# Scheduling the SSD, normalisation and pooling slices one per slot beside the attention units of the mixer

A Trainium2 kernel in raw Bass, reviewed for correctness before it was run.

## The reference

~~~python
import math
import jax
import jax.numpy as jnp
from jax import lax
import numpy as np
D_MODEL = 1024
BATCH = 1
SEQ = 512
DEPTH = 2
GRID_W = 64
CTX_LEN = 256
EPS = 1e-6
SSD_HEADS = 6
SSD_HEAD_DIM = 64
SSD_INNER = SSD_HEADS * SSD_HEAD_DIM
SSD_GROUPS = 2
SSD_STATE = 128
SSD_CONV = 4
SSD_CHUNK = 128
XBC_DIM = SSD_INNER + 2 * SSD_GROUPS * SSD_STATE
MLA_HEADS = 6
Q_LORA = 256
KV_LORA = 256
QK_NOPE = 64
QK_ROPE = 32
V_HEAD = 64
QK_DIM = QK_NOPE + QK_ROPE
MLA_OUT = MLA_HEADS * V_HEAD
ROPE_THETA = 10000.0
ROPE_PAIRS = QK_ROPE // 4
Q_BLOCK = 128
POOL_WINDOWS = (2, 4, 8, 16)
POOL_GROUPS = len(POOL_WINDOWS)
POOL_GROUP_DIM = 64
POOL_DIM = POOL_GROUPS * POOL_GROUP_DIM
MIX_DIM = SSD_INNER + MLA_OUT + POOL_DIM
D_FF = 4 * D_MODEL
OFF_Z = 0
OFF_XBC = OFF_Z + SSD_INNER
OFF_DT = OFF_XBC + XBC_DIM
OFF_QA = OFF_DT + 2 * SSD_HEADS
OFF_KVA = OFF_QA + Q_LORA
OFF_KROPE = OFF_KVA + KV_LORA
OFF_POOL = OFF_KROPE + QK_ROPE
IN_COLS = OFF_POOL + POOL_DIM
kernel_name = "hybrid_ssd_mla_pool_diffusion_block"
def rmsnorm(u, w):
    uf = u.astype(jnp.float32)
    y = uf * lax.rsqrt(jnp.mean(uf * uf, axis=-1, keepdims=True) + EPS)
    return (y * w.astype(jnp.float32)).astype(u.dtype)
def adaln(cond, mod_w, mod_b):
    m = jax.nn.silu(cond) @ mod_w + mod_b
    return jnp.split(m[..., None, :], 6, axis=-1)
def modulate(h, shift, scale):
    return h * (1.0 + scale) + shift
def squared_relu_mlp(h, w1, w2):
    return jnp.square(jax.nn.relu(h @ w1)) @ w2
def axial_rope_tables(n):
    rows = n // GRID_W
    row = jnp.repeat(jnp.arange(rows, dtype=jnp.float32), GRID_W)
    col = jnp.tile(jnp.arange(GRID_W, dtype=jnp.float32), rows)
    inv_freq = ROPE_THETA ** (-jnp.arange(ROPE_PAIRS, dtype=jnp.float32) / ROPE_PAIRS)
    ang = jnp.stack([row[:, None] * inv_freq, col[:, None] * inv_freq], axis=1)
    return jnp.cos(ang), jnp.sin(ang)
def apply_axial_rope(u, cos, sin):
    shp = u.shape
    ur = u.astype(jnp.float32).reshape(shp[:-1] + (2, 2, ROPE_PAIRS))
    u1, u2 = ur[..., 0, :], ur[..., 1, :]
    bshape = (shp[1],) + (1,) * (u.ndim - 3) + (2, ROPE_PAIRS)
    cos = cos.reshape(bshape)
    sin = sin.reshape(bshape)
    out = jnp.stack([u1 * cos - u2 * sin, u2 * cos + u1 * sin], axis=-2)
    return out.reshape(shp).astype(u.dtype)
def depthwise_conv_centred(u, w, b):
    k = w.shape[0]
    out = lax.conv_general_dilated(u, w[:, None, :].astype(u.dtype), (1,), [((k - 1) // 2, k // 2)],
                                   dimension_numbers=('NWC', 'WIO', 'NWC'),
                                   feature_group_count=u.shape[-1])
    return out + b
def ssd_inputs(proj, conv_w, conv_b, dt_bias):
    bsz, n = proj.shape[:2]
    z = proj[..., OFF_Z:OFF_XBC]
    xbc = jax.nn.silu(depthwise_conv_centred(proj[..., OFF_XBC:OFF_DT], conv_w, conv_b))
    xs = xbc[..., :SSD_INNER].reshape(bsz, n, SSD_HEADS, SSD_HEAD_DIM)
    bm = xbc[..., SSD_INNER:SSD_INNER + SSD_GROUPS * SSD_STATE].reshape(bsz, n, SSD_GROUPS, SSD_STATE)
    cm = xbc[..., SSD_INNER + SSD_GROUPS * SSD_STATE:].reshape(bsz, n, SSD_GROUPS, SSD_STATE)
    dt_raw = proj[..., OFF_DT:OFF_QA].astype(jnp.float32).reshape(bsz, n, 2, SSD_HEADS)
    dt = jax.nn.softplus(dt_raw + dt_bias.astype(jnp.float32))
    return z, xs, bm, cm, dt
def segsum_exp(a):
    l = a.shape[-1]
    cs = jnp.cumsum(a, axis=-1)
    diff = cs[..., :, None] - cs[..., None, :]
    mask = jnp.tril(jnp.ones((l, l), dtype=bool))
    return jnp.exp(jnp.where(mask, diff, -jnp.inf))
def ssd_chunked_scan(xs, dt, a, b_mat, c_mat, h0):
    f32 = jnp.float32
    bsz, n = xs.shape[:2]
    nc = n // SSD_CHUNK
    r = SSD_HEADS // SSD_GROUPS
    dt = dt.astype(f32)
    x = (xs.astype(f32) * dt[..., None]).reshape(bsz, nc, SSD_CHUNK, SSD_GROUPS, r, SSD_HEAD_DIM)
    adt = jnp.moveaxis((dt * a.astype(f32)).reshape(bsz, nc, SSD_CHUNK, SSD_GROUPS, r), 2, -1)
    bm = b_mat.astype(f32).reshape(bsz, nc, SSD_CHUNK, SSD_GROUPS, SSD_STATE)
    cm = c_mat.astype(f32).reshape(bsz, nc, SSD_CHUNK, SSD_GROUPS, SSD_STATE)
    a_cs = jnp.cumsum(adt, axis=-1)
    l_mat = segsum_exp(adt)
    cb = jnp.einsum('bclgn,bcsgn->bcgls', cm, bm)
    y_diag = jnp.einsum('bcgrls,bcsgrp->bclgrp', cb[:, :, :, None] * l_mat, x)
    decay_to_end = jnp.exp(a_cs[..., -1:] - a_cs)
    chunk_states = jnp.einsum('bclgn,bcgrl,bclgrp->bcgrpn', bm, decay_to_end, x)
    chunk_decay = jnp.exp(a_cs[..., -1])
    def carry_step(h, inp):
        s_c, d_c = inp
        return h * d_c[..., None, None] + s_c, h
    h_init = h0.astype(f32).reshape(bsz, SSD_GROUPS, r, SSD_HEAD_DIM, SSD_STATE)
    h_last, h_in = lax.scan(carry_step, h_init,
                            (jnp.moveaxis(chunk_states, 1, 0), jnp.moveaxis(chunk_decay, 1, 0)))
    h_in = jnp.moveaxis(h_in, 0, 1)
    y_off = jnp.einsum('bclgn,bcgrpn,bcgrl->bclgrp', cm, h_in, jnp.exp(a_cs))
    y = (y_diag + y_off).reshape(bsz, n, SSD_HEADS, SSD_HEAD_DIM)
    return y, h_last.reshape(bsz, SSD_HEADS, SSD_HEAD_DIM, SSD_STATE)
def ssd_bidirectional(xs, bm, cm, dt, a, h0_fwd, h0_bwd):
    flip = lambda t: jnp.flip(t, axis=1)
    y_f, h_f = ssd_chunked_scan(xs, dt[:, :, 0], a[0], bm, cm, h0_fwd)
    y_b, h_b = ssd_chunked_scan(flip(xs), flip(dt[:, :, 1]), a[1], flip(bm), flip(cm), h0_bwd)
    return y_f + flip(y_b), h_f, h_b
def ssd_output(y, xs, z, d_skip, norm_w):
    bsz, n = y.shape[:2]
    y = y + xs.astype(jnp.float32) * d_skip.astype(jnp.float32)[:, None]
    g = (y.reshape(bsz, n, SSD_INNER) * jax.nn.silu(z.astype(jnp.float32)))
    g = g.reshape(bsz, n, SSD_GROUPS, SSD_INNER // SSD_GROUPS)
    g = g * lax.rsqrt(jnp.mean(g * g, axis=-1, keepdims=True) + EPS)
    return (g.reshape(bsz, n, SSD_INNER) * norm_w.astype(jnp.float32)).astype(z.dtype)
def mla_qkv(proj, q_a_norm_w, w_q_b, kv_a_norm_w, w_kv_b, rope):
    bsz, n = proj.shape[:2]
    cq = rmsnorm(proj[..., OFF_QA:OFF_KVA], q_a_norm_w)
    q = (cq @ w_q_b).reshape(bsz, n, MLA_HEADS, QK_DIM)
    ckv = rmsnorm(proj[..., OFF_KVA:OFF_KROPE], kv_a_norm_w)
    k_rope = proj[..., OFF_KROPE:OFF_POOL]
    kv = (ckv @ w_kv_b).reshape(bsz, n, MLA_HEADS, QK_NOPE + V_HEAD)
    k_nope, v = kv[..., :QK_NOPE], kv[..., QK_NOPE:]
    q_nope, q_rope = q[..., :QK_NOPE], q[..., QK_NOPE:]
    if rope is not None:
        cos, sin = rope
        q_rope = apply_axial_rope(q_rope, cos, sin)
        k_rope = apply_axial_rope(k_rope, cos, sin)
    q = jnp.concatenate([q_nope, q_rope], axis=-1)
    k = jnp.concatenate([k_nope, jnp.broadcast_to(k_rope[:, :, None, :], (bsz, n, MLA_HEADS, QK_ROPE))], axis=-1)
    return q, k, v
def attend(q, k, v):
    s = jnp.einsum('bqhd,bkhd->bhqk', q, k, preferred_element_type=jnp.float32) * (QK_DIM ** -0.5)
    p = jax.nn.softmax(s, axis=-1).astype(v.dtype)
    return jnp.einsum('bhqk,bkhd->bqhd', p, v)
def attend_blocked(q, k, v):
    bsz, n, h, dq = q.shape
    qb = jnp.moveaxis(q.reshape(bsz, n // Q_BLOCK, Q_BLOCK, h, dq), 1, 0)
    out = lax.map(lambda qi: attend(qi, k, v), qb)
    return jnp.moveaxis(out, 0, 1).reshape(bsz, n, h, v.shape[-1])
def multiscale_pool(u, pool_w, pool_scale):
    bsz, n, _ = u.shape
    uf = u.astype(jnp.float32)
    cs = jnp.pad(jnp.cumsum(uf, axis=1), ((0, 0), (1, 0), (0, 0)))
    t = jnp.arange(n)
    outs = []
    for gi, w in enumerate(POOL_WINDOWS):
        sl = slice(gi * POOL_GROUP_DIM, (gi + 1) * POOL_GROUP_DIM)
        lo = jnp.clip(t - w // 2, 0, n)
        hi = jnp.clip(t + w - w // 2, 0, n)
        csg = cs[..., sl]
        mean = (jnp.take(csg, hi, axis=1) - jnp.take(csg, lo, axis=1)) / (hi - lo).astype(jnp.float32)[:, None]
        outs.append(mean - uf[..., sl])
    d = jnp.stack(outs, axis=2)
    y = jnp.einsum('blgc,gcd->blgd', d, pool_w.astype(jnp.float32)).reshape(bsz, n, POOL_DIM)
    return (y * pool_scale.astype(jnp.float32)).astype(u.dtype)
def hybrid_layer(x, ctx, c, c_ctx, rope, mod_w, mod_b, norm1_w, norm2_w, w_in, conv_w, conv_b,
                 dt_bias, a_log, ssd_d, ssd_norm_w, q_a_norm_w, w_q_b, kv_a_norm_w, w_kv_b,
                 pool_w, pool_scale, w_out, w_mlp1, w_mlp2, update_ctx):
    bsz, n, _ = x.shape
    m = ctx.shape[1]
    sh1, sc1, g1, sh2, sc2, g2 = adaln(c, mod_w, mod_b)
    csh1, csc1, cg1, csh2, csc2, cg2 = adaln(c_ctx, mod_w, mod_b)
    px = modulate(rmsnorm(x, norm1_w), sh1, sc1) @ w_in
    pc = modulate(rmsnorm(ctx, norm1_w), csh1, csc1) @ w_in
    a = -jnp.exp(a_log.astype(jnp.float32))
    zc, xsc, bmc, cmc, dtc = ssd_inputs(pc, conv_w, conv_b, dt_bias)
    zx, xsx, bmx, cmx, dtx = ssd_inputs(px, conv_w, conv_b, dt_bias)
    h_zero = jnp.zeros((bsz, SSD_HEADS, SSD_HEAD_DIM, SSD_STATE), jnp.float32)
    yc, hf_ctx, hb_ctx = ssd_bidirectional(xsc, bmc, cmc, dtc, a, h_zero, h_zero)
    yx, _, _ = ssd_bidirectional(xsx, bmx, cmx, dtx, a, hf_ctx, hb_ctx)
    ssd_x = ssd_output(yx, xsx, zx, ssd_d, ssd_norm_w)
    qc, kc, vc = mla_qkv(pc, q_a_norm_w, w_q_b, kv_a_norm_w, w_kv_b, None)
    qx, kx, vx = mla_qkv(px, q_a_norm_w, w_q_b, kv_a_norm_w, w_kv_b, rope)
    attn_x = attend_blocked(qx, jnp.concatenate([kx, kc], axis=1), jnp.concatenate([vx, vc], axis=1))
    pool_x = multiscale_pool(px[..., OFF_POOL:], pool_w, pool_scale)
    mix_x = jnp.concatenate([ssd_x, attn_x.reshape(bsz, n, MLA_OUT), pool_x], axis=-1) @ w_out
    x = x + g1 * mix_x
    x = x + g2 * squared_relu_mlp(modulate(rmsnorm(x, norm2_w), sh2, sc2), w_mlp1, w_mlp2)
    if update_ctx:
        ssd_c = ssd_output(yc, xsc, zc, ssd_d, ssd_norm_w)
        attn_c = attend(qc, kc, vc).reshape(bsz, m, MLA_OUT)
        pool_c = multiscale_pool(pc[..., OFF_POOL:], pool_w, pool_scale)
        mix_c = jnp.concatenate([ssd_c, attn_c, pool_c], axis=-1) @ w_out
        ctx = ctx + cg1 * mix_c
        ctx = ctx + cg2 * squared_relu_mlp(modulate(rmsnorm(ctx, norm2_w), csh2, csc2), w_mlp1, w_mlp2)
    return x, ctx
def setup_inputs(seed: int = 0) -> dict:
    key = jax.random.key(seed)
    ks = jax.random.split(key, 32)
    f32 = jnp.float32
    def nrm(k, shape, scale):
        return jax.random.normal(k, shape, f32) * scale
    def gain(k, shape):
        return 1.0 + 0.02 * jax.random.normal(k, shape, f32)
    dt0 = jnp.exp(jax.random.uniform(ks[11], (DEPTH, 2, SSD_HEADS), f32, math.log(1e-3), math.log(1e-1)))
    return {
        "x": nrm(ks[0], (BATCH, SEQ, D_MODEL), 1.0),
        "c": nrm(ks[1], (BATCH, D_MODEL), 1.0),
        "ctx": nrm(ks[2], (BATCH, CTX_LEN, D_MODEL), 1.0),
        "c_ctx": nrm(ks[3], (D_MODEL,), 1.0),
        "mod_w": nrm(ks[4], (DEPTH, D_MODEL, 6 * D_MODEL), 0.5 * D_MODEL ** -0.5),
        "mod_b": nrm(ks[5], (DEPTH, 6 * D_MODEL), 0.01),
        "norm1_w": gain(ks[6], (DEPTH, D_MODEL)),
        "norm2_w": gain(ks[7], (DEPTH, D_MODEL)),
        "w_in": nrm(ks[8], (DEPTH, D_MODEL, IN_COLS), D_MODEL ** -0.5),
        "conv_w": nrm(ks[9], (DEPTH, SSD_CONV, XBC_DIM), SSD_CONV ** -0.5),
        "conv_b": nrm(ks[10], (DEPTH, XBC_DIM), 0.01),
        "dt_bias": dt0 + jnp.log(-jnp.expm1(-dt0)),
        "a_log": jnp.log(jax.random.uniform(ks[12], (DEPTH, 2, SSD_HEADS), f32, 1.0, 16.0)),
        "ssd_d": 1.0 + 0.1 * jax.random.normal(ks[13], (DEPTH, SSD_HEADS), f32),
        "ssd_norm_w": gain(ks[14], (DEPTH, SSD_INNER)),
        "q_a_norm_w": gain(ks[15], (DEPTH, Q_LORA)),
        "w_q_b": nrm(ks[16], (DEPTH, Q_LORA, MLA_HEADS * QK_DIM), Q_LORA ** -0.5),
        "kv_a_norm_w": gain(ks[17], (DEPTH, KV_LORA)),
        "w_kv_b": nrm(ks[18], (DEPTH, KV_LORA, MLA_HEADS * (QK_NOPE + V_HEAD)), KV_LORA ** -0.5),
        "pool_w": nrm(ks[19], (DEPTH, POOL_GROUPS, POOL_GROUP_DIM, POOL_GROUP_DIM), POOL_GROUP_DIM ** -0.5),
        "pool_scale": gain(ks[20], (DEPTH, POOL_DIM)),
        "w_out": nrm(ks[21], (DEPTH, MIX_DIM, D_MODEL), MIX_DIM ** -0.5),
        "w_mlp1": nrm(ks[22], (DEPTH, D_MODEL, D_FF), D_MODEL ** -0.5),
        "w_mlp2": nrm(ks[23], (DEPTH, D_FF, D_MODEL), D_FF ** -0.5),
        "final_norm_w": gain(ks[24], (D_MODEL,)),
    }
def reference(x, c, ctx, c_ctx, mod_w, mod_b, norm1_w, norm2_w, w_in, conv_w, conv_b, dt_bias, a_log,
              ssd_d, ssd_norm_w, q_a_norm_w, w_q_b, kv_a_norm_w, w_kv_b, pool_w, pool_scale, w_out,
              w_mlp1, w_mlp2, final_norm_w):
    rope = axial_rope_tables(x.shape[1])
    for i in range(DEPTH):
        x, ctx = hybrid_layer(x, ctx, c, c_ctx, rope, mod_w[i], mod_b[i], norm1_w[i], norm2_w[i], w_in[i],
                              conv_w[i], conv_b[i], dt_bias[i], a_log[i], ssd_d[i], ssd_norm_w[i],
                              q_a_norm_w[i], w_q_b[i], kv_a_norm_w[i], w_kv_b[i], pool_w[i], pool_scale[i],
                              w_out[i], w_mlp1[i], w_mlp2[i], update_ctx=(i < DEPTH - 1))
    return rmsnorm(x, final_norm_w)
_drawn_inputs = setup_inputs
def setup_inputs(seed=0):
    import zlib
    import numpy as np
    out = dict(_drawn_inputs(seed))
    spreads = {}
    factors = {'ctx': 4.965,
     'norm1_w': 6.753,
     'norm2_w': 4.511,
     'conv_b': 64.0,
     'ssd_d': 64.0,
     'ssd_norm_w': 51.283,
     'q_a_norm_w': 8.0,
     'w_q_b': 2.685,
     'kv_a_norm_w': 8.0,
     'pool_scale': 8.0,
     'final_norm_w': 8.204}
    for name, (base, spread) in spreads.items():
        noise = np.random.default_rng([zlib.crc32(name.encode()), seed]).standard_normal(out[name].shape)
        drawn = base * np.exp(spread * noise) if base else spread * noise
        out[name] = jnp.asarray(drawn.astype(out[name].dtype))
    for name, factor in factors.items():
        out[name] = (out[name] * factor).astype(out[name].dtype)
    return out
~~~

## The kernel before

This version passed the check below.

Parts that the change does not touch are left out, as marked.

~~~python
from contextlib import ExitStack
import concourse.bass as bass
from concourse import mybir
F32 = mybir.dt.float32
F32R = mybir.dt.float32r
BF16 = mybir.dt.bfloat16
ALU = mybir.AluOpType
ACT = mybir.ActivationFunctionType
AX = mybir.AxisListType
P = 128
D_MODEL, SEQ, CTX_LEN, DEPTH = 1024, 512, 256, 2
T = SEQ + CTX_LEN
KB = D_MODEL // P
EPS = 1e-6
HEADS, HD, GROUPS, STATE = 6, 64, 2, 128
INNER = HEADS * HD
GH = HEADS // GROUPS
GW = GH * HD
QK_NOPE, QK_ROPE, V_HEAD = 64, 32, 64
QK_DIM = QK_NOPE + QK_ROPE
LORA = 256
D_FF = 4 * D_MODEL
NCH = T // P
XCH = SEQ // P
GAP = 8
XO = GAP
CO = GAP + SEQ + GAP
ROW = CO + CTX_LEN + GAP
SPAN = CO + CTX_LEN - XO
B_MISC, B_KVA, B_XS, B_B, B_C, B_QA, B_Z, B_POOL = 0, 1, 3, 6, 8, 10, 12, 15
NBLK = 17
CTX_BLOCKS = B_C
B_ATT = B_KVA
IN_PANELS, OUT_PANELS, FF_GROUPS = NBLK, KB, 4
LAYER_PANELS = IN_PANELS + OUT_PANELS + FF_GROUPS * 2 * KB
MOD_PANELS = 6 * KB
SH1, SC1, G1, SH2, SC2, G2 = range(6)
MOD_EARLY = KB
MOD_START = KB
MOD_IN = IN_PANELS + 1
MOD_OUT = 2 * (OUT_PANELS - 1)
MOD_PER_GROUP = MOD_PANELS // FF_GROUPS
FIRST_IN = MOD_START
FIRST_OUT = FIRST_IN + MOD_IN
FIRST_MLP = FIRST_OUT + MOD_OUT
PV = {}
# ... lines 47 to 51 left out
NPV = _at
CV = {}
# ... lines 54 to 58 left out
NCV = _at
# ... lines 60 to 63 left out
def build(nc, panels, mod_early, mod_late, x_in, cond_in, cond_rows, params, final_w, consts, masks, wqb_in, wkvb_in, poolw_in, out):
    ctx = ExitStack()
    with ctx:
# ... lines 67 to 125 left out
        DTN = NCH * 2 * HEADS
# ... lines 127 to 129 left out
        g = [ctx.enter_context(nc.psum_tensor(f"g{i}", [P, 1024], F32)) for i in range(2)]
        m01 = ctx.enter_context(nc.psum_tensor("m01", [P, 1024], F32))
        pair = ctx.enter_context(nc.psum_tensor("pair", [P, 1024], F32))
        pd, pmod = pair[:, 0:512], pair[:, 512:1024]
        def sem(name):
            return ctx.enter_context(nc.semaphore(name))
# ... lines 136 to 151 left out
        def before(L, name):
            return L * added[name]
        names = ("gaps_zero", "conv_done", "tok_ready",
                 "xw_ready", "st_ready", "hb_ready", "hf_ready",
                 "cb_ready", "r_ready", "e_ready", "m_ready", "m_used", "yoff_ready", "ytok_ready", "yt_ready", "gated",
                 "crstd_ready", "code_ready", "gsq_ready", "gsum_ready", "grstd_ready", "ssd_done",
                 "v_done", "swapped", "kr_done", "kr_rows", "q_ready", "q_copied", "m_sum",
                 "rope_done", "k_ready", "k_copied", "s_ready", "max_ready", "p_ready", "pt_ready", "pt_act", "pt_dve",
                 "pv_ready", "ao_ready", "at_ready", "at_act", "at_dve", "pool_sum", "pool_mm", "pool_done", "mix_hi", "mix_lo",
                 "q_loaded", "kv_loaded", "poolw_loaded")
        S = [{**both_layers, **{n: sem(f"{n}_{L}") for n in names}} for L in range(DEPTH)]
        block = ctx.enter_context(nc.Block())
        def c_(name, rows=slice(0, P)):
            return cst[rows, CV[name][0]:CV[name][1]]
        def p_(L, name, i=0, n=1):
            return par[:, L, PV[name][0] + i:PV[name][0] + i + n]
        ident, ones = c_("ident"), c_("ones")
        parts = (0, 1)
        def out_parts(L):
            return (0, 1) if L < DEPTH - 1 else (0,)
        def out_tokens(L):
            return T if L < DEPTH - 1 else SEQ
        def block_parts(L, blk):
            return (0, 1) if L < DEPTH - 1 or blk < CTX_BLOCKS else (0,)
        def span(L, blk):
            return SPAN if len(block_parts(L, blk)) > 1 else SEQ
        def ctx_seen(L, blk):
            return 1 + L * IN_PANELS + min(blk + 1, IN_PANELS if L < DEPTH - 1 else CTX_BLOCKS)
        RUN_OUT, RUN_MLP = [1, 2 + FF_GROUPS], [2, 3 + FF_GROUPS]
        NORM_RUN = [0, RUN_OUT[0], RUN_MLP[0] + FF_GROUPS - 1, RUN_OUT[1], RUN_MLP[1] + FF_GROUPS - 1]
        NORMS = 2 * DEPTH + 1
        first_panel = [L * LAYER_PANELS for L in range(DEPTH)]
        LAST_PANEL = DEPTH * LAYER_PANELS - 1
        CODES = ((B_KVA, "kva_norm"), (B_QA, "qa_norm"))
        MIX = (B_Z, B_Z + 1, B_Z + 2, B_ATT, B_ATT + 1, B_ATT + 2, B_POOL, B_POOL + 1)
        MIX_ORDER = (0, 1, 2, 6, 7, 3, 4, 5)
        def hb(c):
            return proj[:, B_XS:B_XS + 3, :].rearrange("p b w -> p (b w)")[:, c * INNER:(c + 1) * INNER]
        def swapped_rows(n):
            return (rstd if n else wide[:, 0])[QK_NOPE:QK_DIM, 0:SEQ]
        def at_bank(c):
            return g[c % 2][:, 512 * (c // 2 % 2):512 * (c // 2 % 2) + INNER]
        def value_bank(c):
            return g[0][:, 512 * (c % 2):512 * (c % 2) + INNER]
        BACK = (5, 4, 3, 2, 1)
        FORW = (4, 5, 0, 1, 2, 3)
        def wanted(L):
            return [c for c in FORW if c < XCH or L < DEPTH - 1]
        def units(L):
            return [(h, c) for h in range(HEADS) for c in range(out_tokens(L) // P)]
        def slices(L):
            out = [("back", j, c) for j, c in enumerate(BACK)]
            seen = 0
            for j, c in enumerate(FORW):
                if c in wanted(L):
                    out += [("tiles0", j, c, seen), ("tiles1", j, c, seen), ("sum", j, c, seen), ("gate", j, c, seen)]
                    seen += 1
                else:
                    out.append(("state", j, c))
            out += [("norm0",), ("norm1",), ("norm2",), ("pool0",), ("pool1",)]
            twos = max(0, len(out) - len(units(L)))
            return [out[2 * n:2 * n + 2] for n in range(twos)] + [[x] for x in out[2 * twos:]]
        def slots(L):
            return range(max(len(units(L)) + 1, len(slices(L))))
        def kchunks(c):
            return range(NCH) if c < XCH else range(XCH, NCH)
        def prepares(L, t):
            us = units(L)
            if t < len(us) and us[t][0] + 1 < HEADS and us[t][1] < 2:
                return us[t][0] + 1, us[t][1]
            return None, None
        DTI = {n: i for i, ns in enumerate((("v",), ("mag",), ("e",), ("den",), ("s",), ("s2", "csn"), ("poly", "w"), ("dt",),
                                            ("adt",), ("ecs",))) for n in ns}
        def dv(name):
            return dts[:, DTI[name], :]
        def by_chunk(name):
            return dv(name).rearrange("p (c d h) -> p c d h", c=NCH, d=2)
        def by_dir(name):
            return dv(name).rearrange("p (d c h) -> p d c h", d=2, c=NCH)
        @block.sync
        def _(sp):
            def raw_dma(n, i=0, stride=0):
                sp.wait_ge(lo_ready, n - 1 + stride * i)
                sp.dma_start(w_raw[:, n % 2], panels[bass.ds(n + stride * i, 1)].rearrange("a p k n -> p (a k) n"))\
                  .then_inc(raw_loaded[n % 2], 16)
            def block_dma(q, i=0, stride=0):
                if q > 1:
                    sp.wait_ge(mod_step, q - 1 + stride * i)
                sp.dma_start(mod_rows[:, q % 2], mod_late[bass.ds(q + stride * i, 1)].rearrange("a p k -> p (a k)"))\
                  .then_inc(mod_loaded[q % 2], 16)
            def cond_dma():
                sp.dma_start(cond_b[:], cond_rows).then_inc(cond_loaded, 16)
            def early_dma(b):
                a, z = b * MOD_EARLY // 2, (b + 1) * MOD_EARLY // 2
                sp.dma_start(mod_raw[:, a:z], mod_early[a:z].rearrange("a p k n -> p a k n")).then_inc(early_loaded[b], 16)
            sp.dma_start(cond[:], cond_in).then_inc(cond_loaded, 16)
            cond_dma()
            block_dma(0)
            block_dma(1)
            sp.dma_start(cst[:], consts).then_inc(const_loaded, 16)
            sp.dma_start(msk[:], masks).then_inc(const_loaded, 16)
            sp.dma_start(par[:], params).then_inc(const_loaded, 16)
            sp.dma_start(fin_w[:], final_w).then_inc(const_loaded, 16)
            early_dma(0)
            block_dma(2)
            block_dma(3)
            sp.dma_start(xres[:], x_in).then_inc(x_loaded, 16)
            block_dma(4)
            block_dma(5)
            early_dma(1)
            for q in range(6, MOD_START):
                block_dma(q)
            for n in range(2):
                sp.dma_start(w_raw[:, n], panels[n]).then_inc(raw_loaded[n], 16)
            for n in range(2):
                raw_dma(2 + n)
                block_dma(FIRST_IN + n)
            with sp.Fori(0, (IN_PANELS - 1) // 2 - 1) as i:
                for n in range(2):
                    raw_dma(4 + n, i, 2)
                    block_dma(FIRST_IN + 2 + n, i, 2)
            raw_dma(IN_PANELS + 1)
# ... lines 274 to 299 left out
        def _(pool):
# ... lines 301 to 361 left out
            def ropes(L):
                s = S[L]
                R = slice(QK_NOPE, QK_DIM)
# ... lines 365 to 385 left out
        def _(act):
            A = nc.scalar.activation
# ... lines 388 to 452 left out
            def code_rstd(L, j):
# ... lines 454 to 457 left out
                W = T if len(block_parts(L, CODES[j][0])) > 1 else SEQ
# ... lines 459 to 487 left out
            def mixer(L):
# ... lines 489 to 534 left out
                ins.then_inc(s["kr_rows"], 1)
                us = units(L)
                sl = slices(L)
                def tiles(c, seen, gr):
                    for d in range(2):
                        t = 4 * seen + 2 * gr + d
                        act.wait_ge(s["r_ready"], t + 1)
                        if t >= 2:
                            act.wait_ge(s["m_ready"], t - 1)
                        if t >= 4 and t % 4 == 0:
                            act.wait_ge(s["ytok_ready"], seen)
                        for hh in range(GH):
                            h = GH * gr + hh
                            ins = A(E[:, d, hh * P:(hh + 1) * P], m01[:, 512 * d + hh * P:512 * d + (hh + 1) * P], ACT.Exp,
                                    bias=by_dir("csn")[:, d, c, h:h + 1])
                        ins.then_inc(s["e_ready"], 1)
                def group_rstd(srcs, n):
                    if n:
                        act.wait_ge(s["ssd_done"], n)
                    for src, a, z in srcs:
                        ins = A(rstd[:, a:z], src, ACT.Ln, bias=eps[:], scale=1.0 / GW)
                    link(ins)
                    A(rstd[:, 0:n_out], rstd[:, 0:n_out], ACT.Exp, scale=-0.5).then_inc(s["grstd_ready"], 1)
                def square(slot, b):
                    to = XO + span(L, B_Z + b)
                    return A(wide[:, slot, XO:to], proj[:, B_Z + b, XO:to], ACT.Square)
                def slice_work(kind, *x):
                    if kind == "tiles0":
                        tiles(x[1], x[2], 0)
                    elif kind == "tiles1":
                        tiles(x[1], x[2], 1)
                    elif kind == "norm0":
                        act.wait_ge(s["gated"], len(wanted(L)))
                        square(0, 0)
                        square(1, 1).then_inc(s["gsq_ready"], 1)
                    elif kind == "norm1":
                        act.wait_ge(s["gsum_ready"], 1)
                        act.wait_ge(s["rope_done"], HEADS)
                        square(0, 2).then_inc(s["gsq_ready"], 1)
                        group_rstd([(m01[:, 0:n_out], 0, n_out)], 0)
                    elif kind == "norm2":
                        act.wait_ge(s["gsum_ready"], 2)
                        group_rstd([(pd[:, 0:SEQ], 0, SEQ), (pmod[:, 0:CTX_LEN], SEQ, T)][0:len(out_parts(L))], 1)
                        group_rstd([(m01[:, 0:n_out], 0, n_out)], 2)
                    elif kind in ("pool0", "pool1"):
                        b = int(kind[4:])
                        act.wait_ge(s["pool_mm"], b + 1)
                        for part in out_parts(L):
                            (a, z), (pa, pz) = part_columns(part)
                            ins = A(proj[:, B_POOL + b, pa:pz], m01[:, a:z], ACT.Copy, scale=p_(L, "pool_scale", b))
                        ins.then_inc(s["pool_done"], 1)
                for t in slots(L):
                    if 1 <= t <= len(us):
                        act.wait_ge(s["pt_ready"], t)
                        if t >= 2:
                            act.wait_ge(s["pv_ready"], t - 1)
                        A(PT[:, XCH:NCH, :], g[1][:, SEQ:T], ACT.Copy).then_inc(s["pt_act"], 1)
                    if t < len(us):
                        lo = 0 if us[t][1] < XCH else SEQ
                        act.wait_ge(s["max_ready"], t + 1)
                        if t >= 2:
                            act.wait_ge(s["pt_ready"], t - 1)
                        A(Pm[:, t % 2, lo:T], g[0][:, lo:T], ACT.Exp, bias=sm[:, t % 2, 0:1], scale=float(QK_DIM) ** -0.5,
                          accum_out=sm[:, t % 2, 1:2]).then_inc(s["p_ready"], 1)
                    for work in sl[t] if t < len(sl) else ():
                        slice_work(*work)
                    h, stage = prepares(L, t)
                    if h is not None:
                        prepare(h, stage)
                def mix_hi(k):
                    for part in out_parts(L):
                        (a, z), (pa, pz) = part_columns(part)
                        ins = A(act_hi[:, k, a:z], proj[:, MIX[k], pa:pz], ACT.Copy)
                    ins.then_inc(s["mix_hi"], 1)
                if L == 0:
                    act.wait_ge(cond_loaded, 48)
                    A(cond_b[:], cond_b[:], ACT.Silu).then_inc(cond_ready, 1)
                act.wait_ge(s["pv_ready"], len(us))
                act.wait_ge(s["ssd_done"], 3)
                mix_hi(MIX_ORDER[0])
                for c in range(0, nq, 2):
                    act.wait_ge(s["at_ready"], c + 1)
                    A(proj[:, B_ATT:B_ATT + 3, chunk_at(c):chunk_at(c) + P], at_bank(c).rearrange("p (b t) -> p b t", b=3),
                      ACT.Copy).then_inc(s["at_act"], 1)
                for k in MIX_ORDER[1:5]:
                    mix_hi(k)
                act.wait_ge(s["at_act"], (nq + 1) // 2)
                act.wait_ge(s["at_dve"], nq // 2)
                for k in MIX_ORDER[5:]:
                    mix_hi(k)
            def mlp(L):
                n_out = out_tokens(L)
                n0 = first_panel[L] + IN_PANELS + OUT_PANELS
                S2 = 2 * KB
                hid = L * FF_GROUPS * KB
                def group(i, ex, last):
                    for j in range(KB):
                        act.wait_ge(panel_used, 1 + n0 + j + 1 + ex + S2 * i)
                        A(tmp[:, j % 2, 0:n_out], g[(n0 + j) % 2][:, 0:n_out], ACT.Relu).then_inc(relu_ready, 1)
                        act.wait_ge(hid_ready, hid + j + 1 + ex // 2 + KB * i)
                        A(h_hi[:, j, 0:n_out], sq[:, j % 2, 0:n_out], ACT.Copy).then_inc(hid_hi, 1)
                        hi_part(n0 + j + 2 + ex, i, S2)
                    run, out = RUN_MLP[L] + ex // S2, n0 + KB + ex
                    for j in range(KB):
                        if j:
                            square(run, j - 1, n_out, out + j - 1, i, S2)
                        if not (last and j >= KB - 2):
                            hi_part(out + j + 2, i, S2)
                    square(run, KB - 1, n_out, out + KB - 1, i, S2)
                if L < DEPTH - 1:
                    with act.Fori(0, FF_GROUPS) as i:
                        group(i, 0, False)
                else:
                    with act.Fori(0, FF_GROUPS - 1) as i:
                        group(i, 0, False)
                    group(0, S2 * (FF_GROUPS - 1), True)
            act.wait_ge(cond_loaded, 32)
            A(cond[:], cond[:], ACT.Silu).then_inc(cond_ready, 1)
            A(cond_b[:], cond_b[:], ACT.Silu).then_inc(cond_ready, 1)
            nc.scalar.preload_act_table_set("natural_log_exp_and_others")
            act.wait_ge(x_loaded, 16)
            act.wait_ge(cond_ready, 3)
            for m in range(KB):
                square(0, m, T)
            hi_part(0)
# ... lines 660 to 683 left out
        def _(dve):
            TT, TS, STT = nc.vector.tensor_tensor, nc.vector.tensor_scalar, nc.vector.scalar_tensor_tensor
# ... lines 686 to 746 left out
            def small(L):
# ... lines 748 to 760 left out
                link(STT(out=dv("poly"), in0=dv("poly"), scalar=1.0, in1=dv("s"), op0=ALU.add, op1=ALU.mult))
                link(TS(dv("v"), dv("v"), 0.0, None, ALU.max))
                link(STT(out=dv("dt"), in0=dv("poly"), scalar=2.0, in1=dv("v"), op0=ALU.mult, op1=ALU.add))
                STT(out=dv("adt").rearrange("p (c j) -> p c j", c=NCH), in0=dv("dt").rearrange("p (c j) -> p c j", c=NCH),
# ... lines 765 to 798 left out
            def mixer(L):
# ... lines 800 to 803 left out
                weigh(L, 0)
                us = units(L)
                sl = slices(L)
                def tiles(c, seen, gr):
                    dve.wait_ge(s["cb_ready"], seen + 1)
# ... lines 809 to 841 left out
                        if j == 0:
                            link(nc.vector.tensor_copy(hb(c - 1), src))
                        else:
                            link(TT(by_head(hb(c - 1)), by_head(hb(c)), per_head(by_chunk("mag")[:, c, 1, :]), ALU.mult))
                            link(TT(hb(c - 1), hb(c - 1), src, ALU.add))
                        dve.sem_inc(s["hb_ready"], 1)
                        weigh(L, j + 1)
                    elif kind == "state":
                        forward(*x)
                    elif kind == "tiles0":
                        tiles(x[1], x[2], 0)
                    elif kind == "tiles1":
                        tiles(x[1], x[2], 1)
                    elif kind == "sum":
                        j, c, seen = x
                        y = ytok[:]
                        if seen:
                            dve.wait_ge(s["yt_ready"], seen)
                        link(TT(by_head(y), by_head(tok[:, c, 0:INNER]), per_head(p_(L, "ssd_d", 0, HEADS)), ALU.mult))
                        dve.wait_ge(s["yoff_ready"], seen + 1)
                        dve.wait_ge(s["m_used"], seen + 1)
                        for d in range(2):
                            if (d == 0 and j > 0) or (d == 1 and c < NCH - 1):
                                link(TT(by_head(E[:, d, :]), by_head(m01[:, 512 * d:512 * d + INNER]),
                                        per_head(by_dir("ecs")[:, d, c, :]), ALU.mult))
                                link(TT(y, y, E[:, d, :], ALU.add))
                        link(TT(y, y, pmod[:, 0:INNER], ALU.add))
                        dve.sem_inc(s["ytok_ready"], 1)
                    elif kind == "gate":
                        j, c, seen = x
                        if j < NCH - 1:
                            forward(j, c)
                    elif kind == "norm1":
                        group_norm(0)
                    elif kind == "norm2":
                        group_norm(1)
                        group_norm(2)
                def slice_end(kind, *x):
                    if kind == "gate":
                        j, c, seen = x
                        dve.wait_ge(s["yt_ready"], seen + 1)
                        dve.wait_ge(s["z_done"], before(L, "z_done") + 3)
                        zz = proj[:, B_Z:B_Z + 3, chunk_at(c):chunk_at(c) + P]
                        TT(zz, pmod[:, 0:3 * P].rearrange("p (b t) -> p b t", b=3), zz, ALU.mult).then_inc(s["gated"], 1)
                for t in slots(L):
                    if t < len(us):
                        lo = 0 if us[t][1] < XCH else SEQ
                        dve.wait_ge(s["s_ready"], t + 1)
                        link(nc.vector.tensor_reduce(sm[:, t % 2, 2:3], g[0][:, lo:T], AX.X, ALU.max))
                        TS(sm[:, t % 2, 0:1], sm[:, t % 2, 2:3], -float(QK_DIM) ** -0.5, None, ALU.mult).then_inc(s["max_ready"], 1)
                    if 1 <= t <= len(us):
                        h, c = us[t - 1]
                        dve.wait_ge(s["pt_ready"], t)
                        if t >= 2:
                            dve.wait_ge(s["pv_ready"], t - 1)
                        if c < XCH:
                            nc.vector.tensor_copy(PT[:, 0:XCH, :], g[1][:, 0:SEQ]).then_inc(s["pt_dve"], 1)
                        else:
                            dve.sem_inc(s["pt_dve"], 1)
                        link(nc.vector.reciprocal(sm[:, (t - 1) % 2, 3:4], sm[:, (t - 1) % 2, 1:2]))
                    for work in sl[t] if t < len(sl) else ():
                        slice_work(*work)
                    if 1 <= t <= len(us):
                        dve.wait_ge(s["pv_ready"], t)
                        TS(ao[:, c, h * V_HEAD:(h + 1) * V_HEAD], g[1][:, T:T + V_HEAD], sm[:, (t - 1) % 2, 3:4], None, ALU.mult)\
                            .then_inc(s["ao_ready"], 1)
                    for work in sl[t] if t < len(sl) else ():
                        slice_end(*work)
                nq = n_out // P
                for c in range(1, nq, 2):
                    dve.wait_ge(s["at_ready"], c + 1)
                    nc.vector.tensor_copy(proj[:, B_ATT:B_ATT + 3, chunk_at(c):chunk_at(c) + P],
                                          at_bank(c).rearrange("p (b t) -> p b t", b=3)).then_inc(s["at_dve"], 1)
                dve.wait_ge(s["at_ready"], nq)
                for n, k in enumerate(MIX_ORDER):
                    dve.wait_ge(s["mix_hi"], n + 1)
                    for part in out_parts(L):
                        (a, z), (pa, pz) = part_columns(part)
                        ins = TT(act_lo[:, k, a:z], proj[:, MIX[k], pa:pz], act_hi[:, k, a:z].bitcast(F32), ALU.subtract)
                    ins.then_inc(s["mix_lo"], 1)
            def block_product(q, i=0, stride=0):
                if q:
                    dve.wait_ge(mod_step, q + stride * i)
                dve.wait_ge(mod_loaded[q % 2], 16 * (q // 2 + 1) + 8 * stride * i)
                layer = int(q >= FIRST_MLP)
                m = q if q < FIRST_IN else q + KB if q < FIRST_MLP else q - FIRST_MLP
                for v in range(2):
                    total = modv[:, layer, bass.ds(m + stride * i, 1), v] if stride else modv[:, layer, m:m + 1, v]
                    ins = STT(out=mod_rows[:, q % 2] if v else pair[:], in0=mod_rows[:, q % 2], scalar=1.0, in1=cond_b[:, v],
                              op0=ALU.mult, op1=ALU.mult, accum_out=total)
                ins.then_inc(mod_step, 1)
            def add_gated(L, n, gate, m, i=0, stride=0):
                dve.wait_ge(panel_used, 1 + n + 1 + stride * i)
                for part in out_parts(L):
                    (a, z), _ = part_columns(part)
                    ins = STT(out=xres[:, m, a:z], in0=g[n % 2][:, a:z], scalar=modv[:, L, gate * KB + m, part:part + 1],
                              in1=xres[:, m, a:z], op0=ALU.mult, op1=ALU.add)
                ins.then_inc(psum_free, 1)
            def mlp(L):
                n_out = out_tokens(L)
                n0 = first_panel[L] + IN_PANELS + OUT_PANELS
                S2 = 2 * KB
                hid = L * FF_GROUPS * KB
                def group(i, ex, last):
                    for j in range(KB):
                        if L == 0:
                            block_product(FIRST_MLP + j, i, MOD_PER_GROUP)
                        m = hid + j + ex // 2
                        dve.wait_ge(relu_ready, m + 1 + KB * i)
                        STT(out=sq[:, j % 2, 0:n_out], in0=g[(n0 + j) % 2][:, 0:n_out], scalar=0.0, in1=tmp[:, j % 2, 0:n_out],
                            op0=ALU.max, op1=ALU.mult).then_inc(hid_ready, 1)
                        dve.wait_ge(hid_ready, m + 1 + KB * i)
                        dve.sem_inc(psum_free, 1)
                        dve.wait_ge(hid_hi, m + 1 + KB * i)
                        TT(h_lo[:, j, 0:n_out], sq[:, j % 2, 0:n_out], h_hi[:, j, 0:n_out].bitcast(F32), ALU.subtract)\
                            .then_inc(hid_lo, 1)
                        lo_part(n0 + j + 2 + ex, i, S2)
                    run = RUN_MLP[L] + ex // S2
                    for j in range(KB):
                        if L == 0 and KB + j < MOD_PER_GROUP:
                            block_product(FIRST_MLP + KB + j, i, MOD_PER_GROUP)
                        if j:
                            add_square(run, j - 1, n_out, i)
                        add_gated(L, n0 + KB + j + ex, G2, j, i, S2)
                        if not (last and j >= KB - 2):
                            lo_part(n0 + KB + j + 2 + ex, i, S2)
                    add_square(run, KB - 1, n_out, i)
# ... lines 969 to 1040 left out
        def _(pe):
            mm = nc.tensor.matmul
            def begin(n, free_ctx, i=0, stride=0):
                pe.wait_ge(lo_ready, n + 1 + stride * i)
                if n > 1 or stride:
                    pe.wait_ge(psum_free, 1 + max(n - 1, 0) + stride * i)
                    if free_ctx is not None:
                        pe.wait_ge(ctx_free, free_ctx + stride * i)
# ... lines 1049 to 1082 left out
            def norm_sums(v):
                W = T if v < 2 * DEPTH - 1 else SEQ
# ... lines 1085 to 1108 left out
            def mixer(L):
# ... lines 1110 to 1240 left out
                            ins = mm(pmod[:, h * HD:(h + 1) * HD], M[:, h // GH, 0, (h % GH) * P:(h % GH + 1) * P],
                                     tok[:, c, h * HD:(h + 1) * HD], start=True, stop=True)
                        ins.then_inc(s["m_used"], 1)
                    elif kind == "gate":
                        j, c, seen = x
                        if j < NCH - 1:
                            state(c, len(BACK) + j, pd)
                def slice_end(kind, *x):
                    if kind == "gate":
                        j, c, seen = x
                        pe.wait_ge(s["ytok_ready"], seen + 1)
                        for b in range(3):
                            ins = nc.tensor.transpose(pmod[:, b * P:(b + 1) * P], ytok[:, b * P:(b + 1) * P], ident)
                        ins.then_inc(s["yt_ready"], 1)
                    elif kind == "norm0":
                        pe.wait_ge(s["gsq_ready"], 1)
                        group_sums(0)
                    elif kind == "norm1":
                        pe.wait_ge(s["gsq_ready"], 2)
                        pe.wait_ge(s["grstd_ready"], 1)
                        group_sums(1)
                    elif kind in ("pool0", "pool1"):
                        b = int(kind[4:])
                        pe.wait_ge(s["pool_sum"], b + 1)
                        pe.wait_ge(s["poolw_loaded"], 16)
                        if b:
                            pe.wait_ge(s["pool_done"], 1)
                        else:
                            pe.wait_ge(s["grstd_ready"], 3)
                        for part in out_parts(L):
                            (a, z), (pa, pz) = part_columns(part)
                            ins = mm(m01[:, a:z], poolw[:, b, :], proj[:, B_POOL + b, pa:pz], start=True, stop=True)
                        ins.then_inc(s["pool_mm"], 1)
                pe.wait_ge(s["v_done"], NCH)
                pe.wait_ge(s["kr_rows"], 1)
                bank_free(0, 1)
                us = units(L)
                sl = slices(L)
                nq = n_out // P
                for t in slots(L):
                    if t < len(us):
                        h, c = us[t]
                        if t:
                            pe.wait_ge(s["p_ready"], t)
                        pe.wait_ge(s["rope_done"], h + 1)
                        pe.wait_ge(s["k_copied"], h + 1)
                        for a, z in ((0, SEQ), (SEQ, T)) if c < XCH else ((SEQ, T),):
                            ins = mm(g[0][:, a:z], qT[0:QK_DIM, h % 2, c * P:(c + 1) * P], kT[0:QK_DIM, h % 2, a:z],
                                     start=True, stop=True)
                        ins.then_inc(s["s_ready"], 1)
                    if 1 <= t <= len(us):
                        h, c = us[t - 1]
                        pe.wait_ge(s["p_ready"], t)
                        if t >= 2:
                            pe.wait_ge(s["ao_ready"], t - 1)
                        if prepares(L, t - 1)[0] is not None:
                            bank_free(*prepares(L, t - 1))
                        for kc in kchunks(c):
                            ins = nc.tensor.transpose(g[1][:, kc * P:(kc + 1) * P], Pm[:, (t - 1) % 2, kc * P:(kc + 1) * P], ident)
                        ins.then_inc(s["pt_ready"], 1)
                    for work in sl[t] if t < len(sl) else ():
                        slice_work(*work)
                    if 1 <= t <= len(us):
                        h, c = us[t - 1]
                        pe.wait_ge(s["pt_act"], t)
                        pe.wait_ge(s["pt_dve"], t)
                        for kc in kchunks(c):
                            ins = mm(g[1][:, T:T + V_HEAD], PT[:, kc, :], vtok[:, kc, h * V_HEAD:(h + 1) * V_HEAD],
                                     start=(kc == kchunks(c)[0]), stop=(kc == NCH - 1))
                        ins.then_inc(s["pv_ready"], 1)
                    for work in sl[t] if t < len(sl) else ():
                        slice_end(*work)
                    if prepares(L, t)[0] is not None:
                        if t:
                            pe.wait_ge(s["ao_ready"], t)
                        prepare(*prepares(L, t))
                pe.wait_ge(s["ao_ready"], len(us))
                for c in range(nq):
                    if c >= 4:
                        pe.wait_ge(s["at_dve" if c % 2 else "at_act"], c // 2 - 1)
                    for b in range(3):
                        ins = nc.tensor.transpose(at_bank(c)[:, b * P:(b + 1) * P], ao[:, c, b * P:(b + 1) * P], ident)
                    ins.then_inc(s["at_ready"], 1)
                pe.wait_ge(s["at_act"], (nq + 1) // 2)
                pe.wait_ge(s["at_dve"], nq // 2)
            def norm_block(v):
                def ready(k):
                    pe.wait_ge(norm_lo, KB * v + k + 1)
                    if v < 2 * DEPTH - 1:
                        pe.wait_ge(ctx_lo, KB * v + k + 1)
                return ready
            def mix_block(L):
                def ready(k):
                    pe.wait_ge(S[L]["mix_lo"], k + 1)
                return ready
            pe.wait_ge(const_loaded, 64)
            pe.wait_ge(cond_ready, 3)
            for b in range(2):
                pe.wait_ge(early_loaded[b], 16)
                for q in range(b * MOD_EARLY // 2, (b + 1) * MOD_EARLY // 2):
                    early_mod(q)
            for L in range(DEPTH):
                first = first_panel[L]
                both = L < DEPTH - 1
                in0, out0, n0 = first, first + IN_PANELS, first + IN_PANELS + OUT_PANELS
                norm_sums(2 * L)
                def in_ctx(j):
                    return 1 + L * IN_PANELS + max(j - 1, 0)
                with pe.Fori(0, CTX_BLOCKS // 4) as i:
                    two_panels(in0, act_split, True, norm_block(2 * L), (in_ctx(0), in_ctx(1)), i, 4)
                    for j in range(2, 4):
                        panel(in0 + j, act_split, True, in_ctx(j), None, i, 4)
                for j in range(CTX_BLOCKS, IN_PANELS):
                    panel(in0 + j, act_split, both, in_ctx(j) if both else None)
                    if j in (8, 12):
                        code_sums(L, (j - 8) // 4)
                    if j >= 14:
                        turn_chunk(L, j - 14)
                pe.wait_ge(mod_ready, 2 + 2 * L)
                mixer(L)
                two_panels(out0, act_split, both, mix_block(L), order=MIX_ORDER)
                for j in range(2, OUT_PANELS):
                    panel(out0 + j, act_split, both)
                norm_sums(2 * L + 1)
                with pe.Fori(0, FF_GROUPS) as i:
                    def hidden(k):
                        pe.wait_ge(hid_lo, L * FF_GROUPS * KB + k + 1 + KB * i)
                    two_panels(n0, act_split, both, norm_block(2 * L + 1), i=i, stride=2 * KB)
                    for j in range(2, 2 * KB):
                        if j < KB:
                            panel(n0 + j, act_split, both, i=i, stride=2 * KB)
# ... lines 1372 to 1374 left out
def kernel(**inputs):
# ... lines 1376 to 1472 left out
    for name in arrays:
        arrays[name] = np.ascontiguousarray(arrays[name])
        args.append(nc.dram_tensor(name, arrays[name].shape, mybir.dt.from_np(arrays[name].dtype), kind="ExternalInput").ap())
    args.append(nc.dram_tensor("out", (P, KB, SEQ), F32, kind="ExternalOutput").ap())
# ... lines 1477 to 1480 left out
~~~

## The change

The mixer interleaves attention units with slices of SSD scan, group normalisation and pooling work, and ACT, DVE and PE walk the same slot list. `slices(L)` used to pack pairs into the first slots when a layer has more slices than units. It now returns a flat list, so each slot takes at most one slice through `sl[t:t+1]`. `slots(L)` already covers the longer of the two sequences, so a layer with more slices than units runs a few slots with slice work only.

~~~diff
--- before.py
+++ after.py
@@ -208,10 +208,9 @@
                     seen += 1
                 else:
                     out.append(("state", j, c))
             out += [("norm0",), ("norm1",), ("norm2",), ("pool0",), ("pool1",)]
-            twos = max(0, len(out) - len(units(L)))
-            return [out[2 * n:2 * n + 2] for n in range(twos)] + [[x] for x in out[2 * twos:]]
+            return out
         def slots(L):
             return range(max(len(units(L)) + 1, len(slices(L))))
         def kchunks(c):
             return range(NCH) if c < XCH else range(XCH, NCH)
@@ -595,9 +594,9 @@
                         if t >= 2:
                             act.wait_ge(s["pt_ready"], t - 1)
                         A(Pm[:, t % 2, lo:T], g[0][:, lo:T], ACT.Exp, bias=sm[:, t % 2, 0:1], scale=float(QK_DIM) ** -0.5,
                           accum_out=sm[:, t % 2, 1:2]).then_inc(s["p_ready"], 1)
-                    for work in sl[t] if t < len(sl) else ():
+                    for work in sl[t:t + 1]:
                         slice_work(*work)
                     h, stage = prepares(L, t)
                     if h is not None:
                         prepare(h, stage)
@@ -898,15 +897,15 @@
                             nc.vector.tensor_copy(PT[:, 0:XCH, :], g[1][:, 0:SEQ]).then_inc(s["pt_dve"], 1)
                         else:
                             dve.sem_inc(s["pt_dve"], 1)
                         link(nc.vector.reciprocal(sm[:, (t - 1) % 2, 3:4], sm[:, (t - 1) % 2, 1:2]))
-                    for work in sl[t] if t < len(sl) else ():
+                    for work in sl[t:t + 1]:
                         slice_work(*work)
                     if 1 <= t <= len(us):
                         dve.wait_ge(s["pv_ready"], t)
                         TS(ao[:, c, h * V_HEAD:(h + 1) * V_HEAD], g[1][:, T:T + V_HEAD], sm[:, (t - 1) % 2, 3:4], None, ALU.mult)\
                             .then_inc(s["ao_ready"], 1)
-                    for work in sl[t] if t < len(sl) else ():
+                    for work in sl[t:t + 1]:
                         slice_end(*work)
                 nq = n_out // P
                 for c in range(1, nq, 2):
                     dve.wait_ge(s["at_ready"], c + 1)
@@ -1297,9 +1296,9 @@
                             bank_free(*prepares(L, t - 1))
                         for kc in kchunks(c):
                             ins = nc.tensor.transpose(g[1][:, kc * P:(kc + 1) * P], Pm[:, (t - 1) % 2, kc * P:(kc + 1) * P], ident)
                         ins.then_inc(s["pt_ready"], 1)
-                    for work in sl[t] if t < len(sl) else ():
+                    for work in sl[t:t + 1]:
                         slice_work(*work)
                     if 1 <= t <= len(us):
                         h, c = us[t - 1]
                         pe.wait_ge(s["pt_act"], t)
@@ -1307,9 +1306,9 @@
                         for kc in kchunks(c):
                             ins = mm(g[1][:, T:T + V_HEAD], PT[:, kc, :], vtok[:, kc, h * V_HEAD:(h + 1) * V_HEAD],
                                      start=(kc == kchunks(c)[0]), stop=(kc == NCH - 1))
                         ins.then_inc(s["pv_ready"], 1)
-                    for work in sl[t] if t < len(sl) else ():
+                    for work in sl[t:t + 1]:
                         slice_end(*work)
                     if prepares(L, t)[0] is not None:
                         if t:
                             pe.wait_ge(s["ao_ready"], t)
~~~

## The check

The check is the build for the chip, then a run in the instruction-level simulator with its race detector on. The run must end, and the outputs must be finite and agree with the reference within bounds. The ways it can end:

A. it passes
B. a data race: two accesses to the same memory (SBUF, PSUM or DRAM) that nothing orders, a PSUM bank conflict among them
C. a semaphore race: a wait that different increments can meet, or an increment or clear that is not ordered with a wait and can change what the wait sees
D. deadlock or hang: instructions wait on each other for ever, whether the build finds the cycle, the simulator stops, or the run times out
E. NaN or inf turns up in an output or on the way
F. wrong values: finite, but they differ from the reference by more than the check allows
G. a read of memory that was never written or still holds another tile's data, or an access out of bounds
H. the build refuses the kernel: no space, an operand or instruction that the hardware rules do not allow, or a check of the builder such as low-precision accumulation
I. the chip stops the program with an error

## The review, before the run

**Counts.**
- Layer 0 has 36 units and 5 + 6·4 + 5 = 34 slices. `twos` was already 0, so its schedule is unchanged over 37 slots.
- Layer 1 has 24 units and 5 + 2 + 4·4 + 5 = 28 slices, and `twos` was 4. Its slices used to fill slots 0–23, with one attention slot (24) after `pool1`.
- Layer 1 now has 28 slots: `norm0` at 23, `norm1` at 24, `norm2` at 25, `pool0` at 26, `pool1` at 27. Unit work ends at slot 24.

**Indexing.** `sl[t:t+1]` gives one tuple or nothing, and `slice_work(*work)` unpacks it correctly. Unit code is guarded by `t < len(us)` and `1 <= t <= len(us)`, and `prepares` returns None past the units. Safe.

**Deadlock.** Slice order is the same on ACT, DVE and PE.
- Slot 24: ACT issues the PT copy before `norm1`. PE gets `pt_act` and `pt_dve`, raises `pv_ready`, and only then waits for `gsq_ready` 2 and `grstd_ready` 1. DVE's `group_norm(0)` needs only ACT's `grstd_ready`. No cycle.
- Slots 25–27: `gsum_ready` 2, `ssd_done` 1 and 2, `grstd_ready` 3, `pool_mm` and `pool_done` 1 each come from an earlier or independent step.
- The SSD chunks of layer 1 move by exactly four slots and a head has four units, so their alignment with `prepares` is unchanged.

**Semaphore totals.** Each slice still runs once, so every total is unchanged.

**PSUM.** The tail slices use `m01`, `pd` and `pmod`, while the transposes after the loop write `g`. `pool1` overwrites `m01` after `pool_done` 1. `wide` and `rstd` are reused later than before.

**Layer 1 tail on ACT (least trusted).** `pool1` writes `proj[:, B_POOL + 1, pa:pz]` from ACT with `ins.then_inc(s["pool_done"], 1)`. `mix_hi(7)` reads that block on ACT, since `MIX[7]` is `B_POOL + 1`. In the code shown, the only wait on `pool_done` is PE's wait for 1, so nothing waits for 2.

The old schedule ordered the pair indirectly. After `pool1` in slot 23, ACT issued the slot 24 PT copy with `pt_act` 24. PE waited for it and raised `pv_ready` 24, and ACT met `act.wait_ge(s["pv_ready"], len(us))` before any `mix_hi`. Layer 0 still has this chain, with `pool1` in slot 33 and units through slot 36.

In layer 1, `pool1` now follows all of that. ACT's waits between the write and the read are:
- `pv_ready` 24, raised in slot 24, before `pool1`;
- `ssd_done` 3, raised by the slot 25 work;
- `at_ready` 1 and 3, raised by PE after waiting for `ao_ready` 24. With `nq` = 4, the `if c >= 4` wait never runs, so PE learns nothing of the later ACT copy.

`act.wait_ge(s["at_act"], ...)` comes only after `MIX_ORDER[1:5]`, which contains 7. No completion therefore orders the `pool1` write before the `mix_hi(7)` read. `pool0` is covered by `pool_done` 1, PE, then `pool_mm` 2.

Program order on one engine is not enough. The Trainium skill's VectorE page reports stale reads by a later instruction on the same engine without a semaphore, and a ScalarE accumulator case among them. The kernel follows that rule itself: `link(ins)` stands between `Ln` and `Exp`, ACT waits for its own `at_act`, and DVE waits for its own `mod_step` and `hid_ready`. The race detector should report this pair. The remaining doubt is whether it accepts ACT's order with several copies in between; values would then be right.

**Numerics and dtypes.** Unchanged.

A 17%, B 74%, C 2%, D 3%, E 0.5%, F 2%, G 0.5%, H 0.5%, I 0.5%

Forecast: B

## The result

The version failed with a data race.

~~~text
RaceCondition: Single-core race (core 0)
READ(proj_55) without proper synchronization with prior op WRITE(proj_55) which is Activation instruction #757, but this READ is only synchronized with Activation instructions through #756.
Prior Instruction I-2467 : ACT Activation wait:S[pool_mm_1]>=2 out=[dt.float32@proj_55_set+12680:[[13464, 128], [1, 512]]] in=[dt.float32@m01_set:[[1024, 128], [1, 512]], 0, dt.float32@par_64_set+245:[[276, 128], [1, 1]], 0] func=ActivationFunctionType.Copy  update:S[pool_done_1]++1
Current Instruction I-2478 : ACT Activation out=[dt.float32r@act_hi_51_set+5376:[[6144, 128], [1, 512]]] in=[dt.float32@proj_55_set+12680:[[13464, 128], [1, 512]], 0, 1, 0] func=ActivationFunctionType.Copy  update:S[mix_hi_1]++1
~~~

## The repair

A later version passed the same check. Against the failing version:

~~~diff
--- before.py
+++ after.py
@@ -604,18 +604,19 @@
                     for part in out_parts(L):
                         (a, z), (pa, pz) = part_columns(part)
                         ins = A(act_hi[:, k, a:z], proj[:, MIX[k], pa:pz], ACT.Copy)
                     ins.then_inc(s["mix_hi"], 1)
                 if L == 0:
                     act.wait_ge(cond_loaded, 48)
                     A(cond_b[:], cond_b[:], ACT.Silu).then_inc(cond_ready, 1)
                 act.wait_ge(s["pv_ready"], len(us))
                 act.wait_ge(s["ssd_done"], 3)
+                act.wait_ge(s["pool_done"], 2)
                 mix_hi(MIX_ORDER[0])
                 for c in range(0, nq, 2):
                     act.wait_ge(s["at_ready"], c + 1)
                     A(proj[:, B_ATT:B_ATT + 3, chunk_at(c):chunk_at(c) + P], at_bank(c).rearrange("p (b t) -> p b t", b=3),
                       ACT.Copy).then_inc(s["at_act"], 1)
                 for k in MIX_ORDER[1:5]:
                     mix_hi(k)
                 act.wait_ge(s["at_act"], (nq + 1) // 2)
                 act.wait_ge(s["at_dve"], nq // 2)
~~~

## Why

**The fault.** The changed line is `return out` in `slices(L)`. It removes the pairing that used to place layer 1's `pool1` one slot before the last attention work.

For layer 1, `units` gives 6·4 = 24 entries. `slices` gives 5 "back", 2 "state", 4·4 forward pieces and 5 tail pieces, 28 in all. Before the change `twos` was 4, the list was folded to 24 slots, and `pool1` sat in slot 23. After it, `pool1` sits in slot 27, while the last PT copy and its `pt_act` remain in slot 24.

**What ordered the pair before.** After `pool1` in slot 23, ACT issued the PT copy of slot 24 and raised `pt_act` to 24. PE waited for that and raised `pv_ready` to 24. ACT then passed `act.wait_ge(s["pv_ready"], len(us))` before any `mix_hi`. The wait counts attention products, but it also proved that `pool1` had finished.

**What orders it after.** In slot 27 ACT runs the `pool1` copy into `proj[:, B_POOL + b, pa:pz]` and raises `pool_done` to 2. Every later wait on ACT up to the read is met without that copy:
- `pv_ready` 24 rests on the ACT work of slot 24.
- `ssd_done` 3 belongs to the norm slices, which come before the pool slices.
- `at_ready` comes from PE after its loop. The latest pool work PE has heard of from ACT is `pool_done` 1, the `pool0` copy.

`mix_hi` then runs in the order 0, 1, 2, 6, 7. `mix_hi(7)` reads block `MIX[7]`, which is `B_POOL + 1` = 16.

**The message.** A `proj` row has 17·792 = 13464 elements, and block 16 from column 8 starts at 16·792 + 8 = 12680, the offset printed for both instructions. The `act_hi` offset 5376 is 7·768, so the reader is `mix_hi(7)`. The writer waits on `pool_mm_1` at 2 and updates `pool_done_1`, so it is `pool1` of layer 1. "Only synchronized ... through #756", with the write at #757, fits `pool0` being the last copy known complete. That #756 is exactly that copy is an inference from the code.

Layer 0 keeps the old chain: `pool1` is in slot 33 and PT copies run through slot 36.

**The repair.** The only added line is `act.wait_ge(s["pool_done"], 2)` before `mix_hi(MIX_ORDER[0])`. The increment is attached to the writing copy, so reaching 2 means that the copy has completed. This cures the missing order rather than hiding it from the checker. The wait can be met, because `pool1` precedes it on ACT and PE issues the `pool1` matmul before its final transposes. In layer 0 the wait orders nothing new.

The flat list and the `sl[t:t + 1]` loops are untouched by the repair and passed with it. The slicing edits play no part in the fault beyond walking the new list.

**Not settled.** Whether other unordered pairs lay behind the first report in the failing version is not shown, but the race detector reported none in the passing run of the repaired version. A wait placed later, just before `mix_hi(7)`, would probably serve too (not run).

## On a chip

Nothing shown settles harm on a chip. The Trainium skill's VectorE page measures stale same-engine reads only between back-to-back operations and says that one intervening VectorE operation removes them, while here six ACT copies lie between write and read by the code's order. ScalarE is not measured for such a pair, so the ordering is unproven rather than shown to fail.

## The review in hindsight

The review forecast B and named the exact pair, `pool1`'s write and the read in `mix_hi(7)`. The deciding step was asking what each ACT wait before the read proves: "No completion therefore orders the `pool1` write before the `mix_hi(7)` read." It also found the accidental cover in the old schedule and saw that `pool0` stays covered through `pool_done` 1, which fits the printed #756.

One flaw is small. "The SSD chunks of layer 1 move by exactly four slots" holds from the first "tiles0" entry on, but the "back" and "state" entries before it (indices 0 to 6) move by only 0 to 3 slots. Those entries were not examined separately. This did not affect the forecast, and the repaired version passes with the same schedule.

## What to carry to other kernels

When a schedule change moves work past the last step whose wait used to cover it, list each reader of that work's output and find the wait that proves its completion. A wait written for other work may have been carrying the order by accident. Where one engine reads what it wrote earlier, program order did not satisfy this race detector even with other copies in between; check for a wait or an explicit drain that proves the writing instruction complete, for example a wait on the semaphore attached to the writing instruction, at the count which that write raises. If a semaphore's last increment has no waiter, check what else orders that last write.
